# A change to a kernel

A Trainium2 kernel in Tile. Each change is traced through the code before it is run; then its result is given, and at the end why.

## The inputs

From the reference program:

~~~python
D_MODEL = 2048
BATCH = 1
SEQ = 256
DEPTH = 1
N_META = 16
POOL_WIDTH = D_MODEL // 2
POOL_WINDOWS = (2, 4, 8, 16)
N_POOL_GROUPS = len(POOL_WINDOWS)
POOL_GROUP_DIM = POOL_WIDTH // N_POOL_GROUPS
CONV_WIDTH = D_MODEL // 2
CONV_KERNEL = 31
D_FF = 4 * D_MODEL
IN_COLS = POOL_WIDTH + 2 * CONV_WIDTH + 2 * D_MODEL
RMS_EPS = 1e-6
LN_EPS = 1e-5
kernel_name = "hybrid_pool_conformer_gated_block"
_drawn_inputs = setup_inputs
def setup_inputs(seed: int = 0) -> dict:
    key = jax.random.key(seed)
    ks = jax.random.split(key, 24)
    f32 = jnp.float32
    n = lambda k, shape, s: jax.random.normal(k, shape, f32) * s
    gain = lambda k, shape: 1.0 + 0.05 * jax.random.normal(k, shape, f32)
    return {
        "x": jax.random.normal(ks[0], (BATCH, SEQ, D_MODEL), f32),
        "meta": n(ks[1], (N_META, D_MODEL), 1.0),
        "g_pre_mix": gain(ks[2], (DEPTH, D_MODEL)),
        "w_in": n(ks[3], (DEPTH, D_MODEL, IN_COLS), D_MODEL ** -0.5),
        "w_pool_grp": n(ks[4], (DEPTH, N_POOL_GROUPS, POOL_GROUP_DIM, POOL_GROUP_DIM), POOL_GROUP_DIM ** -0.5),
        "pool_scale": gain(ks[5], (DEPTH, POOL_WIDTH)),
        "w_pool_out": n(ks[6], (DEPTH, POOL_WIDTH, D_MODEL), POOL_WIDTH ** -0.5),
        "w_dw": n(ks[7], (DEPTH, CONV_KERNEL, CONV_WIDTH), CONV_KERNEL ** -0.5),
        "b_dw": n(ks[8], (DEPTH, CONV_WIDTH), 0.02),
        "conv_ln_g": gain(ks[9], (DEPTH, CONV_WIDTH)),
        "conv_ln_b": n(ks[10], (DEPTH, CONV_WIDTH), 0.02),
        "w_conv_out": n(ks[11], (DEPTH, CONV_WIDTH, D_MODEL), CONV_WIDTH ** -0.5),
        "w_o": n(ks[12], (DEPTH, D_MODEL, D_MODEL), D_MODEL ** -0.5),
        "g_post_mix": gain(ks[13], (DEPTH, D_MODEL)),
        "g_pre_mlp": gain(ks[14], (DEPTH, D_MODEL)),
        "w_up": n(ks[15], (DEPTH, D_MODEL, D_FF), D_MODEL ** -0.5),
        "w_down": n(ks[16], (DEPTH, D_FF, D_MODEL), D_FF ** -0.5),
        "g_post_mlp": gain(ks[17], (DEPTH, D_MODEL)),
    }
def setup_inputs(seed=0):
    import zlib
    import numpy as np
    out = dict(_drawn_inputs(seed))
    spreads = {}
    factors = {'b_dw': 3.682, 'conv_ln_b': 6.905}
    for name, (base, spread) in spreads.items():
        noise = np.random.default_rng([zlib.crc32(name.encode()), seed]).standard_normal(out[name].shape)
        drawn = base * np.exp(spread * noise) if base else spread * noise
        out[name] = __import__('jax').numpy.asarray(drawn.astype(out[name].dtype))
    for name, factor in factors.items():
        out[name] = (out[name] * factor).astype(out[name].dtype)
    return out
~~~

## The kernel

This version passes the check below. Parts that the changes do not touch are left out, as marked.

~~~python
from contextlib import ExitStack
import concourse.bass as bass
import concourse.tile as tile
from concourse import mybir
from concourse.masks import make_identity
from concourse._compat import with_exitstack
F32 = mybir.dt.float32
F32R = mybir.dt.float32r
AF = mybir.ActivationFunctionType
ALU = mybir.AluOpType
PSUM = bass.MemoryType.PSUM
P = 128
CK = 4
CW = 512
RMS_EPS = 1e-6
LN_EPS = 1e-5
@with_exitstack
def hybrid_block(ctx: ExitStack, tc: tile.TileContext, ins: dict, out: bass.AP):
    nc = tc.nc
    x = ins["x"][0]
    meta = ins["meta"]
    T, D = x.shape
    M = meta.shape[0]
    L = M + T
    NT = T // P
    KD = D // P
    w_in = ins["w_in"][0]
    w_grp = ins["w_pool_grp"][0]
    NG, GD, _ = w_grp.shape
    w_pool_out = ins["w_pool_out"][0]
    w_conv_out = ins["w_conv_out"][0]
    w_o = ins["w_o"][0]
    w_up = ins["w_up"][0]
    w_down = ins["w_down"][0]
    w_dw = ins["w_dw"][0]
    TAPS, CC = w_dw.shape
    PW = NG * GD
    KP = PW // P
    KC = CC // P
    FF = w_up.shape[1]
    PAD = TAPS - 1 - M
    assert PAD >= 0 and KP == KC == 8
    const = ctx.enter_context(tc.tile_pool(name="const", bufs=1))
    big = ctx.enter_context(tc.tile_pool(name="big", bufs=1))
    raws = ctx.enter_context(tc.tile_pool(name="raws", bufs=3))
    parts = ctx.enter_context(tc.tile_pool(name="parts", bufs=3))
    tmp = ctx.enter_context(tc.tile_pool(name="tmp", bufs=2))
    psA = ctx.enter_context(tc.tile_pool(name="psA", bufs=6, space=PSUM))
    psB = ctx.enter_context(tc.tile_pool(name="psB", bufs=2, space=PSUM))
    def f32(ap):
        return ap.bitcast(F32)
    def acc_tile(name):
        return psA.tile([P, CW], F32, tag="acc", name=name)
    def misc_tile(name):
# ... lines 55 to 70 stand in the diff
                 .rearrange("(k p) c -> p k c", p=P), shape) for kc in range(0, nk, ck)]
    NB = D // CW
    NP = FF // D
    G0 = PW + 2 * CC
    HALF = (2 * CK, CW // 2)
    HW_ = CW // 2
    stream = []
    for h in range(CC // HW_):
        for c0 in (PW, PW + CC):
            stream += columns(w_in, 0, KD, c0 + h * HW_, HALF)
    for h in range(PW // HW_):
        stream += columns(w_in, 0, KD, h * HW_, HALF)
    for h in range(2 * D // HW_):
        stream += columns(w_in, 0, KD, G0 + h * HW_, HALF)
    stream.append((w_grp.rearrange("g (k p) c -> p (g k) c", p=P), (NG * GD // P, GD)))
    for w, nk in ((w_pool_out, KP), (w_conv_out, KC)):
        for h in range(D // HW_):
# ... lines 88 to 93 stand in the diff
        for n in range(NB):
            stream += columns(w_down, i * KD, KD, n * CW)
    FIRST = KD // HALF[0]
    opened = []
    at = {"n": 0}
    def open_chunk():
# ... lines 100 to 109 stand in the diff
        for i in range(loads):
            sl = slice(i * rows // loads, (i + 1) * rows // loads)
            nc.sync.dma_start(raw[:, sl, :], src[:, sl, :])
        def piece(i):
            def f():
                sl = slice(i * k, (i + 1) * k)
                nc.scalar.copy(hi[:, sl, :], raw[:, sl, :])
                nc.vector.tensor_sub(lo[:, sl, :], raw[:, sl, :], f32(hi[:, sl, :]))
            return f
        opened.append((hi, lo, [piece(i) for i in range(pieces)]))
    def split_pieces(c):
        while opened[c][2]:
            opened[c][2].pop(0)()
    def fetch(ahead=2):
        for c in range(ahead + 1):
            if c == len(opened) and at["n"] < len(stream):
# ... lines 126 to 131 stand in the diff
    ones = const.tile([P, P], F32, name="ones")
    nc.gpsimd.memset(ones, 1.0)
    warm = const.tile([P, 1], F32, name="warm")
    def warm_up(func):
        nc.scalar.activation(warm, ones[:, 0:1], func)
    x_in = big.tile([P, NT, D], F32, tag="k8", bufs=2, name="x_in")
    m_in = big.tile([M, D], F32, tag="a", name="m_in")
    xv = x.rearrange("(t p) d -> p t d", p=P)
    XB = D // CW
    cols, n_cols = {}, 0
    for name in ("g_pre_mix", "pool_scale", "b_dw", "conv_ln_g", "conv_ln_b", "g_pre_mlp"):
        cols[name] = n_cols
        n_cols += ins[name].shape[1] // P
    vecs = const.tile([P, n_cols], F32, name="vecs")
    def load_rows(queue, *names):
        rows = const.tile([48, P], F32, name=f"rows_{names[0]}")
        n = 0
        for name in names:
            v = ins[name][0].rearrange("(k p) -> k p", p=P)
            queue.dma_start(rows[n:n + v.shape[0], :], v)
            n += v.shape[0]
        return rows, n, names[0]
    def rows_to_columns(rows, n, name):
        pv = misc_tile(f"pv_{name}")
        nc.tensor.transpose(pv[:, :n], rows[:n, :], ident[:n, :n])
        nc.vector.tensor_copy(vecs[:, cols[name]:cols[name] + n], pv[:, :n])
    def col(name, k):
        return vecs[:, cols[name] + k:cols[name] + k + 1]
    def load_x(b):
        sl = slice(b * CW, (b + 1) * CW)
        nc.sync.dma_start(x_in[:, :, sl], xv[:, :, sl])
    pre_rows = load_rows(nc.scalar, "g_pre_mix")
    nc.scalar.dma_start(m_in, meta)
    for b in range(XB):
        load_x(b)
        if b % 2 == 0:
            open_chunk()
    other_rows = load_rows(nc.gpsimd, "pool_scale", "b_dw", "conv_ln_g", "conv_ln_b", "g_pre_mlp")
    taps_in = big.tile([TAPS, CC], F32, tag="c", name="taps_in")
    nc.gpsimd.dma_start(taps_in, w_dw)
# ... lines 172 to 177 stand in the diff
        pt = acc_tile(f"xt_{k}")
        sl = slice(k * P, (k + 1) * P)
        nc.tensor.transpose(pt[:, 0:M], m_in[:, sl], ident[:M, :M])
        for t in range(NT):
            nc.tensor.transpose(pt[:, M + t * P:M + (t + 1) * P], x_in[:, t, sl], ident)
        nc.scalar.activation(u[:, k, 0, :], pt[:, :L], AF.Copy, scale=col("g_pre_mix", k))
        nc.vector.scalar_tensor_tensor(
            u[:, k, 1, :], pt[:, :L], col("g_pre_mix", k), f32(u[:, k, 0, :]),
            op0=ALU.mult, op1=ALU.subtract)
    def sq_tile(b, t):
        sl = slice(b * CW, (b + 1) * CW)
        junk = tmp.tile([P, CW], F32, tag="junk", bufs=1, name=f"sqx_{b}_{t}")
        src, n = (x_in[:, t, sl], P) if t < NT else (m_in[:, sl], M)
        nc.scalar.activation(junk[:n, :], src, AF.Square, accum_out=ssq[:n, t, b:b + 1])
    def newton(r, q, var):
        nc.vector.tensor_mul(q, r, r)
        nc.vector.tensor_mul(q, q, var)
        nc.vector.tensor_scalar(q, q, -0.5, 1.5, op0=ALU.mult, op1=ALU.add)
        nc.vector.tensor_mul(r, r, q)
    rb = const.tile([P, L], F32, name="rb")
    sc = {}
    def scale_roots():
        tot = tmp.tile([P, NT + 1], F32, tag="tot", name="tot0")
        nc.vector.reduce_sum(tot, ssq, axis=mybir.AxisListType.X)
# ... lines 202 to 207 stand in the diff
        for t in range(NT + 1):
            n = P if t < NT else M
            dg = tmp.tile([P, P], F32, tag="diag", bufs=3, name=f"diag_{t}")
            nc.vector.tensor_scalar_mul(dg[:n, :n], ident[:n, :n], r[:n, t:t + 1])
            sc["diag"].append(dg)
    def scale_rows():
        pb = misc_tile("pb")
        for t, lo_, n in [(NT, 0, M)] + [(t, M + t * P, P) for t in range(NT)]:
            nc.tensor.matmul(pb[:, lo_:lo_ + n], ones[:n, :], sc["diag"][t][:n, :n],
                             start=True, stop=True)
        nc.vector.tensor_copy(rb, pb[:, :L])
    def mm3(acc, hi, lo, act, k, cs, first, last):
        off = act.shape[3] - acc.shape[1]
        for n, (w, a) in enumerate(((hi, 0), (hi, 1), (lo, 0))):
            nc.tensor.matmul(acc, w[:, k[0], cs], act[:, k[1], a, off:],
                             start=first and n == 0, stop=last and n == 2)
    def mm2(acc, hi, lo, act, k, cs, first, last, ts=slice(0, T), begin=None):
        off = act.shape[3] - T
        ta = slice(off + ts.start, off + ts.stop)
        def high():
            nc.tensor.matmul(acc.rearrange("p (a t) -> p a t", a=2)[:, :, ts], hi[:, k[0], cs],
                             act[:, k[1], :, ta], start=first if begin is None else begin,
                             stop=last)
        def low():
            nc.tensor.matmul(acc[:, ts], lo[:, k[0], cs], act[:, k[1], 0, ta],
                             start=False, stop=False)
        for f in (low, high) if last else (high, low):
            f()
    def acc_tiles(name, n=CW // P):
        return [acc_tile(f"acc_{name}_{j}") for j in range(n)]
    def project(act, nk, evac, name, mm=mm2, width=CW, shape=HALF, fill=0.0):
        ck, cw = shape
        accs = [acc[:, :width] for acc in acc_tiles(name, cw // P)]
        for kc in range(nk // ck):
            hi, lo = fetch()
            for j, acc in enumerate(accs):
                for k in range(ck):
# ... lines 245 to 252 stand in the diff
        s = tmp.tile([P, T], F32, tag="sum", name=f"sum_{name}")
# ... lines 254 to 275 stand in the diff
        gv.append(v)
    def evac_g(j0):
        def f(j, acc):
# ... lines 279 to 287 stand in the diff
            c = first["split"] // HALF[0]
            if c == at["n"]:
                open_chunk()
            opened[c][2].pop(0)()
            first["split"] += 1
    first = {"split": 0}
    accs = [acc[:, :L] for acc in acc_tiles("v0", HW_ // P)]
    squares = [(b, t) for b in range(XB) for t in range(NT + 1)]
    LEAD = 3
    for k in range(-LEAD, KD):
        if k + LEAD < KD:
            x_tile(k + LEAD)
# ... lines 300 to 332 stand in the diff
        def f(j, acc):
# ... lines 334 to 340 stand in the diff
        return (sums[:, g * GK:KP, :], sums[:, KP + (g - 1) * GK:, :])[g % 2]
    def pool_items(g):
        w = 1 << g
        src = level(g - 1)[:, GK:, :] if g else z
        dst = level(g)
        lo_ = 2 * w - 1
        q0 = g * GK
        box = {}
        def add(q):
            def f():
                nc.vector.tensor_add(dst[:, q:q + GK, lo_:], src[:, q:q + GK, lo_:],
                                     src[:, q:q + GK, lo_ - w:L - w])
            return f
        def diff():
            box["dm"] = dm = tmp.tile([P, GK, T], F32, tag="junk", bufs=1, name=f"dm_{g}")
# ... lines 356 to 366 stand in the diff
    def sum_items(key, dst, src):
        def add4():
            nc.vector.tensor_add(dst()[:, 0:4, :], src()[:, 0:4, :], src()[:, 4:8, :])
        def add2():
            nc.vector.tensor_add(dst()[:, 0:2, :], dst()[:, 0:2, :], dst()[:, 2:4, :])
            nc.vector.tensor_add(dst()[:, 0, :], dst()[:, 0, :], dst()[:, 1, :])
        def across():
            ln[key] = ps = misc_tile(f"cs_{key}")
            nc.tensor.matmul(ps[:, :T], ones, dst()[:, 0, :], start=True, stop=True)
        return [(1.1, add4), (1.0, add2), LATER, (0, across)]
    def ln_start():
        ln["sq"] = big.tile([P, KC, T], F32, tag="a", name="sq")
    def ln_mean():
        ln["mean"] = mean = tmp.tile([P, T], F32, tag="v", bufs=5, name="mean")
        nc.vector.tensor_scalar_mul(mean, ln["m"][:, :T], 1.0 / CC)
    QW = 4
    def wide(ap):
        return ap[:, None, :].broadcast_to([P, QW, T])
    def ln_center(q):
# ... lines 386 to 418 stand in the diff
        for j in range(GK):
            q = g * GK + j
            acc = acc_tile(f"acc_grp_{q}")[:, :T]
# ... lines 422 to 430 stand in the diff
    def ln_items(q0):
        c = conv["c"][:, q0:q0 + QW, :]
# ... lines 433 to 459 stand in the diff
    def evac_conv(j0):
        def f(j, acc):
            s = tmp.tile([P, T], F32, tag="sum", name=f"conv_{j0 + j}")
            nc.vector.tensor_mul(s, acc, sg[1][:, j0 + j, :])
            nc.vector.tensor_add(s, s, sg[0][:, j0 + j, :])
            split(m, j0 + j, s)
# ... lines 466 to 474 stand in the diff
                                 start=kk == 0 and n == 0, stop=kk == nk - 1 and n == 2)
    def project_t(act, nk, evac, name):
        accs = acc_tiles(name, NT)
        for kc in range(nk // CK):
            hi, lo = fetch()
            for t, acc in enumerate(accs):
                block_t(acc, hi, lo, act, kc, nk, t)
                if kc == nk // CK - 1:
                    evac(t, acc)
    def project_t_but_two(act, nk, accs):
        n = nk // CK
        for kc in range(n - 2):
# ... lines 487 to 493 stand in the diff
    h1 = big.tile([P, NT, D], F32, tag="k8", bufs=2, name="h1")
    nc.gpsimd.dma_start(h1, xv)
    g_mix = big.tile([P, D], F32, tag="c", name="g_mix")
    nc.gpsimd.dma_start(g_mix, ins["g_post_mix"].broadcast_to([P, D]))
    g_mlp = big.tile([P, D], F32, tag="a", name="g_mlp")
    nc.gpsimd.dma_start(g_mlp, ins["g_post_mlp"].broadcast_to([P, D]))
    og = big.tile([P, NT, D], F32, tag="k8", bufs=2, name="og")
    class Norm:
        def __init__(self, name):
            self.ssq = const.tile([P, NT, NB], F32, name=f"ssq_{name}")
            self.v, self.q, self.r = (const.tile([P, NT, 1], F32, name=f"{n}_{name}")
                                      for n in "vqr")
        def start(self, t):
            nc.vector.reduce_sum(self.v[:, t], self.ssq[:, t, :NB - 1], axis=mybir.AxisListType.X)
            nc.vector.tensor_scalar(self.v[:, t], self.v[:, t], 1.0 / D, RMS_EPS,
                                    op0=ALU.mult, op1=ALU.add)
        def steps(self, t, times=None):
            v, q, r = self.v[:, t], self.q[:, t], self.r[:, t]
            def root():
                nc.vector.scalar_tensor_tensor(v, self.ssq[:, t, NB - 1:], 1.0 / D, v,
                                               op0=ALU.mult, op1=ALU.add)
                nc.scalar.activation(q, v, AF.Sqrt)
            def newton1():
                nc.vector.reciprocal(r, q)
                nc.vector.scalar_tensor_tensor(q, r, v, r, op0=ALU.mult, op1=ALU.mult)
            def newton2():
                nc.vector.tensor_scalar(q, q, -0.5, 1.5, op0=ALU.mult, op1=ALU.add)
            def newton3():
                if times is None:
                    nc.vector.tensor_mul(r, r, q)
                else:
                    nc.vector.scalar_tensor_tensor(r, r, times, q, op0=ALU.mult, op1=ALU.mult)
            return root, newton1, newton2, newton3
        def finish(self, t, times=None):
            for f in self.steps(t, times):
                f()
    norm1 = Norm("mix")
    norm3 = Norm("mlp")
    def square_of(src, norm, t, n, scale=1.0):
        junk = tmp.tile([P, CW], F32, tag="junk", bufs=1, name=f"sq_{norm}_{n}_{t}")
        nc.scalar.activation(junk, src, AF.Square, scale=scale, accum_out=norm[:, t, n:n + 1])
    def block(n):
        return slice(n * CW, (n + 1) * CW)
    def evac_o(n):
        def f(t, acc):
            square_of(acc, norm1.ssq, t, n)
            nc.vector.tensor_mul(og[:, t, block(n)], acc, g_mix[:, block(n)])
            if n == NB - 2:
                norm1.start(t)
        return f
    def residual(t, n):
        nc.vector.scalar_tensor_tensor(
            h1[:, t, block(n)], og[:, t, block(n)], norm1.r[:, t], h1[:, t, block(n)],
            op0=ALU.mult, op1=ALU.add)
    def m_of(k):
        return m[:, k, :, :]
# ... lines 550 to 574 stand in the diff
        def f(j, acc):
            s = halves(acc, f"up_{j0 + j}")
# ... lines 577 to 636 stand in the diff
            square_of(h1[:, t, block(n)], ssq2, t, n)
        return f
    def scale2():
# ... lines 640 to 646 stand in the diff
        sl = block(n)
        def f(t, acc):
            if i == 0:
                nc.vector.tensor_copy(F[:, t, sl], acc)
                return
            nc.vector.tensor_add(F[:, t, sl], F[:, t, sl], acc)
            if i < NP - 1:
                return
            square_of(F[:, t, sl], norm3.ssq, t, n, scale=r2[:, t:t + 1])
            nc.vector.tensor_mul(F[:, t, sl], F[:, t, sl], g_mlp[:, sl])
            if n == NB - 2:
                norm3.start(t)
            if n == NB - 1:
                norm3.finish(t, r2[:, t:t + 1])
                for q, (b0, b1) in enumerate(((0, 2), (2, 3), (3, 4))):
                    sl_ = slice(b0 * CW, b1 * CW)
                    nc.vector.scalar_tensor_tensor(
                        F[:, t, sl_], F[:, t, sl_], norm3.r[:, t], h1[:, t, sl_],
                        op0=ALU.mult, op1=ALU.add)
                    (nc.sync, nc.scalar)[q % 2].dma_start(ov[:, t, sl_], F[:, t, sl_])
        return f
    for i in range(NP):
        for h in range(1 if i == 0 else 0, NB):
            project(u2, KD, evac_up(h * CW // P), f"up{i}{h}", shape=(CK, CW), fill=1.0)
        for n in range(NB):
            evac = evac_down(i, n)
            if i < NP - 1 or n < NB - 1:
                project_t(f_of, KD, evac, f"dn{i}{n}")
                continue
            last_f = acc_tiles("f_last", NT)
            two = project_t_but_two(f_of, KD, last_f)
            for t in range(NT):
                project_t_two(f_of, KD, last_f, two, t)
                evac(t, last_f[t])
_INS = ["x", "meta", "g_pre_mix", "w_in", "w_pool_grp", "pool_scale", "w_pool_out", "w_dw",
        "b_dw", "conv_ln_g", "conv_ln_b", "w_conv_out", "w_o", "g_post_mix", "g_pre_mlp",
        "w_up", "w_down", "g_post_mlp"]
def kernel(**inputs):
    import numpy as _np
    import concourse.bacc as _bacc
# ... lines 687 to 699 left out
~~~

## The check

Each version is built for the chip and then run in the instruction-level simulator with its race detector on. The run must end, and the outputs must be finite and agree with the reference within bounds. A version can fail by a data race, a semaphore race, a deadlock, NaN or inf, wrong values, a read of memory that it has not written, or a refusal by the build. The simulator fills memory that was never written with NaN and refuses most reads of bytes that still belong to an earlier tile. Tile gives a tile its slot at its first write; tiles of one tag take their slots in the order in which the code first writes them, while other ready work may be reordered; a deadlock over slots is found when the kernel is built.

## Change 1, to the kernel above

~~~diff
--- before.py
+++ after.py
@@ -55,16 +55,29 @@
         return psB.tile([P, CW], F32, tag="misc", name=name)
     ctx.enter_context(tc.manual_schedule())
     pending = []
+    late = []
     LATER = (0, None)
+    FETCH = (0, late)
+    credit = {"us": 0.0}
+    def flush(n=0):
+        while len(late) > n:
+            late.pop(0)()
     def drain(us=None):
-        while pending and (us is None or us > pending[0][0] / 2):
-            cost, f = pending.pop(0)
-            if f is not None:
+        credit["us"] += us or 0.0
+        while pending and (us is None or credit["us"] >= pending[0][0]):
+            cost, f = pending[0]
+            if f is late and late:
+                if us is not None:
+                    break
+                flush()
+            pending.pop(0)
+            if callable(f):
                 f()
                 if us is not None:
-                    us -= cost
-            elif us is not None:
-                return
+                    credit["us"] -= cost
+            elif f is None and us is not None:
+                break
+        credit["us"] = min(credit["us"], pending[0][0]) if pending else 0.0
     def columns(w, k0, nk, c0, shape=(CK, CW)):
         ck, cw = shape
         return [(w[(k0 + kc) * P:(k0 + kc + ck) * P, c0:c0 + cw]
@@ -88,6 +101,7 @@
             stream += columns(w, 0, nk, h * HW_, HALF)
     for n in range(NB):
         stream += columns(w_o, 0, KD, n * CW)
+    spare = {len(stream) + 1: "s0", len(stream) + 2: "s1"}
     for i in range(NP):
         for h in range(NB):
             stream += columns(w_up, 0, KD, i * D + h * CW)
@@ -100,10 +114,14 @@
         n = at["n"]
         at["n"] += 1
         src, (rows, width) = stream[n]
-        raw, hi, lo = (
-            pool.tile([P, CK * CW], dt, tag=tag, name=f"{tag}_{n}")
-            .rearrange("p (k c) -> p k c", k=rows)
-            for pool, tag, dt in ((raws, "raw", F32), (parts, "hi", F32R), (parts, "lo", F32R)))
+        raw = raws.tile([P, CK * CW], F32, tag="raw", name=f"raw_{n}")
+        if n in spare:
+            both = big.tile([P, 2, CK * CW], F32R, tag=spare[n], name=f"parts_{n}")
+            hi, lo = both[:, 0, :], both[:, 1, :]
+        else:
+            hi, lo = (parts.tile([P, CK * CW], F32R, tag=tag, name=f"{tag}_{n}")
+                      for tag in ("hi", "lo"))
+        raw, hi, lo = (t.rearrange("p (k c) -> p k c", k=rows) for t in (raw, hi, lo))
         pieces = rows if n < FIRST + 1 else 1
         k = rows // pieces
         loads = 4 if n < FIRST else 1
@@ -126,6 +144,7 @@
                 open_chunk()
             if c < len(opened):
                 split_pieces(c)
+        flush()
         return opened.pop(0)[:2]
     ident = const.tile([P, P], F32, name="ident")
     make_identity(nc, ident)
@@ -172,6 +191,9 @@
     ssq = const.tile([P, NT + 1, XB], F32, name="ssq")
     nc.gpsimd.memset(ssq, 1.0)
     warm_up(AF.Sqrt)
+    idle = misc_tile("idle")
+    for _ in range(14):
+        nc.tensor.transpose(idle[:, :P], ident, ident)
     rows_to_columns(*pre_rows)
     u = big.tile([P, KD, 2, L], F32R, tag="um", name="u")
     def x_tile(k):
@@ -202,6 +224,7 @@
         nc.vector.tensor_scalar(tot, tot, 1.0 / D, RMS_EPS, op0=ALU.mult, op1=ALU.add)
         r, q = (tmp.tile([P, NT + 1], F32, tag="rs", bufs=5, name=f"rs_{n}_in") for n in "rq")
         nc.scalar.activation(q, tot, AF.Sqrt)
+        warm_up(AF.Sigmoid)
         nc.vector.reciprocal(r, q)
         newton(r, q, tot)
         sc["diag"] = []
@@ -245,8 +268,10 @@
                     kk = kc * ck + k
                     mm(acc, hi, lo, act, (k, kk), slice(j * P, (j + 1) * P), kk == 0, kk == nk - 1)
                 if kc == nk // ck - 1:
+                    flush(1)
                     evac(j, acc)
-            drain(fill)
+                if fill:
+                    drain(fill * P / cw)
     def halves(acc, name):
         t = tmp.tile([P, T], F32, tag="half", name=f"half_{name}")
         nc.scalar.copy(t, acc[:, :T])
@@ -254,22 +279,24 @@
         nc.vector.tensor_add(s, t, acc[:, T:])
         return s
     def split(dst, k, src):
-        nc.scalar.copy(dst[:, k, 0, :], src)
-        nc.vector.tensor_sub(dst[:, k, 1, :], src, f32(dst[:, k, 0, :]))
+        def f():
+            nc.scalar.copy(dst[:, k, 0, :], src)
+            nc.vector.tensor_sub(dst[:, k, 1, :], src, f32(dst[:, k, 0, :]))
+        late.append(f)
     taps = const.tile([P, KC, TAPS], F32, name="taps")
     conv = {}
     gv = []
     def conv_tile(q):
         def first():
-            nc.vector.tensor_scalar(conv["c"][:, q, :], conv["a"][:, q, 0:T], taps[:, q, 0:1],
-                                    col("b_dw", q), op0=ALU.mult, op1=ALU.add)
+            nc.scalar.activation(conv["c"][:, q, :], conv["a"][:, q, 0:T], AF.Identity,
+                                 scale=taps[:, q, 0:1], bias=col("b_dw", q))
         def tap(i):
             def f():
                 c = conv["c"][:, q, :]
                 nc.vector.scalar_tensor_tensor(c, conv["a"][:, q, i:i + T], taps[:, q, i:i + 1],
                                                c, op0=ALU.mult, op1=ALU.add)
             return f
-        return [(0.39, first)] + [(0.39, tap(i)) for i in range(1, TAPS)]
+        return [(0, first)] + [(0.39, tap(i)) for i in range(1, TAPS)]
     def evac_v(j, acc):
         v = tmp.tile([P, L], F32, tag="v", bufs=5, name=f"v_{j}")
         nc.vector.tensor_mul(v, acc[:, :L], rb)
@@ -279,9 +306,11 @@
             q = j0 + j
             g = tmp.tile([P, L], F32, tag="g", name=f"g_{q}")
             nc.vector.tensor_mul(g, acc[:, :L], rb)
-            nc.scalar.activation(g, g, AF.Sigmoid)
-            nc.vector.tensor_mul(conv["a"][:, q, PAD:], gv.pop(0), g)
-            pending.extend(conv_tile(q))
+            def gated():
+                nc.scalar.activation(g, g, AF.Sigmoid)
+                nc.vector.tensor_mul(conv["a"][:, q, PAD:], gv.pop(0), g)
+                pending.extend(conv_tile(q))
+            late.append(gated)
         return f
     def pieces_to(n):
         while first["split"] < min(n, (FIRST + 1) * HALF[0]):
@@ -300,33 +329,34 @@
         pieces_to(k + LEAD + 1 + max(k, 0) * 8 // KD)
         if k < 0:
             continue
-        for _ in range(1 if k >= 3 else 0):
-            if squares:
-                sq_tile(*squares.pop(0))
-        if k == KD - 1:
-            scale_roots()
+        if k >= HALF[0] and k % 2:
+            sq_tile(*squares.pop(0))
         for j, acc in enumerate(accs):
             mm3(acc, *opened[k // HALF[0]][:2], u, (k % HALF[0], k), slice(j * P, (j + 1) * P),
                 k == 0, k == KD - 1)
-    scale_rows()
     del opened[:FIRST]
-    for j, acc in enumerate(accs):
-        evac_v(j, acc)
-    rows_to_columns(*other_rows)
-    pt = misc_tile("taps_t")
-    for q in range(KC):
-        nc.tensor.transpose(pt[:, q * 32:q * 32 + TAPS], taps_in[:, q * P:(q + 1) * P],
-                            ident[:TAPS, :TAPS])
-    nc.vector.tensor_copy(
-        taps, pt[:, :KC * 32].rearrange("p (q t) -> p q t", t=32)[:, :, :TAPS])
-    warm_up(AF.Sigmoid)
-    conv["a"] = big.tile([P, KC, PAD + L], F32, tag="a", name="a")
-    nc.gpsimd.memset(conv["a"][:, :, :PAD], 0.0)
-    conv["c"] = big.tile([P, KC, T], F32, tag="c", name="c")
-    project(u, KD, evac_g(0), "g0", mm=mm3, width=L, fill=1.7)
+    for s_ in squares:
+        sq_tile(*s_)
+    def after_first():
+        scale_rows()
+        for j, acc in enumerate(accs):
+            evac_v(j, acc)
+    def tap_columns():
+        rows_to_columns(*other_rows)
+        pt = misc_tile("taps_t")
+        for q in range(KC):
+            nc.tensor.transpose(pt[:, q * 32:q * 32 + TAPS], taps_in[:, q * P:(q + 1) * P],
+                                ident[:TAPS, :TAPS])
+        nc.vector.tensor_copy(
+            taps, pt[:, :KC * 32].rearrange("p (q t) -> p q t", t=32)[:, :, :TAPS])
+        conv["a"] = big.tile([P, KC, PAD + L], F32, tag="a", name="a")
+        nc.gpsimd.memset(conv["a"][:, :, :PAD], 0.0)
+        conv["c"] = big.tile([P, KC, T], F32, tag="c", name="c")
+    pending += [(0, scale_roots), LATER, LATER, (0, after_first), LATER, (0, tap_columns)]
+    project(u, KD, evac_g(0), "g0", mm=mm3, width=L, fill=2.2)
     for h in range(1, CC // HW_):
-        project(u, KD, evac_v, f"v{h}", mm=mm3, width=L, fill=2.1)
-        project(u, KD, evac_g(h * HW_ // P), f"g{h}", mm=mm3, width=L, fill=1.7)
+        project(u, KD, evac_v, f"v{h}", mm=mm3, width=L, fill=2.5)
+        project(u, KD, evac_g(h * HW_ // P), f"g{h}", mm=mm3, width=L, fill=2.2)
     z = big.tile([P, KP, L], F32, tag="s1", name="z")
     GK = GD // P
     def evac_z(j0):
@@ -334,7 +364,7 @@
             nc.vector.tensor_mul(z[:, j0 + j, :], acc[:, :L], rb)
         return f
     for h in range(PW // HW_):
-        project(u, KD, evac_z(h * HW_ // P), f"z{h}", mm=mm3, width=L, fill=2.1)
+        project(u, KD, evac_z(h * HW_ // P), f"z{h}", mm=mm3, width=L, fill=2.5)
     d = big.tile([P, KP, 2, T], F32R, tag="k8", bufs=2, name="d")
     sums = big.tile([P, 2 * KP - GK, L], F32, tag="k8", bufs=2, name="sums")
     def level(g):
@@ -356,11 +386,11 @@
             nc.vector.scalar_tensor_tensor(
                 dm, dst[:, 0:GK, M:], 1.0 / (2 * w), z[:, q0:q0 + GK, M:],
                 op0=ALU.mult, op1=ALU.subtract)
-            nc.scalar.copy(d[:, q0:q0 + GK, 0, :], dm)
+            late.append(lambda: nc.scalar.copy(d[:, q0:q0 + GK, 0, :], dm))
         def low():
             nc.vector.tensor_sub(d[:, q0:q0 + GK, 1, :], box["dm"], f32(d[:, q0:q0 + GK, 0, :]))
         adds = [(0.65, add(q)) for q in range(0, KP - q0, GK)]
-        return adds[:1] + [(0.65, diff)] + (adds[1:] or [pending.pop(0)]) + [(0.65, low)]
+        return adds[:1] + [(0.65, diff)] + adds[1:] + [FETCH, (0.65, low)]
     pool = [item for g in range(NG) for item in pool_items(g)]
     pending[0:0] = pool
     ln = {}
@@ -386,33 +416,35 @@
         def f():
             c = conv["c"][:, q:q + QW, :]
             nc.vector.tensor_sub(c, c, wide(ln["mean"]))
-            nc.scalar.activation(ln["sq"][:, q:q + QW, :], c, AF.Square)
+            late.append(lambda: nc.scalar.activation(ln["sq"][:, q:q + QW, :], c, AF.Square))
         return f
     def ln_root():
         ln["var"], ln["r"], ln["q"] = (
             tmp.tile([P, T], F32, tag="v", bufs=5, name=f"ln_{n}") for n in ("var", "r", "q"))
         nc.vector.tensor_scalar(ln["var"], ln["v"][:, :T], 1.0 / CC, LN_EPS,
                                 op0=ALU.mult, op1=ALU.add)
-        nc.scalar.activation(ln["q"], ln["var"], AF.Sqrt)
-        warm_up(AF.Sigmoid)
+        def root():
+            nc.scalar.activation(ln["q"], ln["var"], AF.Sqrt)
+            warm_up(AF.Sigmoid)
+        late.append(root)
     def ln_newton():
         nc.vector.reciprocal(ln["r"], ln["q"])
         newton(ln["r"], ln["q"], ln["var"])
     pending += [(0, ln_start)] + sum_items("m", lambda: ln["sq"], lambda: conv["c"])
     pending += [(0.2, ln_mean)] + [(1.1, ln_center(q)) for q in range(0, KC, QW)]
-    pending += sum_items("v", lambda: ln["sq"], lambda: ln["sq"])
-    pending += [(0.2, ln_root), LATER, (1.8, ln_newton)]
+    pending += [FETCH] + sum_items("v", lambda: ln["sq"], lambda: ln["sq"])
+    pending += [(0.2, ln_root), FETCH, (1.8, ln_newton)]
     sg = [None, None]
     def evac_gate(b, j0):
         def f(j, acc):
             s = tmp.tile([P, T], F32, tag="sum", name=f"gate_{b}_{j0 + j}")
             nc.vector.tensor_mul(s, acc, rb[:, M:])
-            nc.scalar.activation(sg[b][:, j0 + j, :], s, AF.Sigmoid)
+            late.append(lambda: nc.scalar.activation(sg[b][:, j0 + j, :], s, AF.Sigmoid))
         return f
     for b in range(2):
         sg[b] = big.tile([P, KD, T], F32, tag=f"s{b}", name=f"sg{b}")
         for h in range(D // HW_):
-            project(u, KD, evac_gate(b, h * HW_ // P), f"gate{b}{h}", mm=mm3, width=T, fill=2.0)
+            project(u, KD, evac_gate(b, h * HW_ // P), f"gate{b}{h}", mm=mm3, width=T, fill=2.15)
     y = big.tile([P, KP, 2, T], F32R, tag="k8", bufs=2, name="y")
     hi, lo = fetch()
     for g in range(NG):
@@ -422,9 +454,9 @@
             for k in range(GK):
                 mm3(acc, hi, lo, d, (g * GK + k, g * GK + k), slice(j * P, (j + 1) * P),
                     k == 0, k == GK - 1)
-            s = tmp.tile([P, T], F32, tag="sum", name=f"grp_{q}")
-            nc.scalar.activation(s, acc, AF.Copy, scale=col("pool_scale", q))
-            split(y, q, s)
+            nc.scalar.activation(y[:, q, 0, :], acc, AF.Copy, scale=col("pool_scale", q))
+            nc.vector.scalar_tensor_tensor(y[:, q, 1, :], acc, col("pool_scale", q),
+                                           f32(y[:, q, 0, :]), op0=ALU.mult, op1=ALU.subtract)
     drain(2.0)
     def ln_out():
         ln["out"] = big.tile([P, KC, 2, T], F32R, tag="k8", bufs=2, name="s_act")
@@ -433,27 +465,30 @@
         sig = ln["sq"][:, q0:q0 + QW, :]
         def normed():
             nc.vector.tensor_mul(c, c, wide(ln["r"]))
-            for q in range(q0, q0 + QW):
-                g_b = dict(scale=col("conv_ln_g", q), bias=col("conv_ln_b", q))
-                nc.scalar.activation(ln["sq"][:, q, :], conv["c"][:, q, :], AF.Sigmoid, **g_b)
-                nc.scalar.activation(conv["c"][:, q, :], conv["c"][:, q, :], AF.Identity, **g_b)
+            def affine():
+                for q in range(q0, q0 + QW):
+                    g_b = dict(scale=col("conv_ln_g", q), bias=col("conv_ln_b", q))
+                    nc.scalar.activation(ln["sq"][:, q, :], conv["c"][:, q, :], AF.Sigmoid, **g_b)
+                    nc.scalar.activation(conv["c"][:, q, :], conv["c"][:, q, :], AF.Identity,
+                                         **g_b)
+            late.append(affine)
         def swish():
             nc.vector.tensor_mul(c, c, sig)
-            nc.scalar.copy(ln["out"][:, q0:q0 + QW, 0, :], c)
+            late.append(lambda: nc.scalar.copy(ln["out"][:, q0:q0 + QW, 0, :], c))
         def low():
             nc.vector.tensor_sub(ln["out"][:, q0:q0 + QW, 1, :], c,
                                  f32(ln["out"][:, q0:q0 + QW, 0, :]))
         return [(1.1, f) for f in (normed, swish, low)]
     def ln_act():
         a_, b_ = ln_items(0), ln_items(QW)
-        pending[0:0] = [a_[0], b_[0], a_[1], b_[1], a_[2], b_[2]]
+        pending[0:0] = [a_[0], b_[0], FETCH, a_[1], b_[1], FETCH, a_[2], b_[2]]
     pending += [(0, ln_out), (0, ln_act)]
     def evac_pool(j0):
         def f(j, acc):
             nc.vector.tensor_mul(sg[0][:, j0 + j, :], acc, sg[0][:, j0 + j, :])
         return f
     for h in range(D // HW_):
-        project(y, KP, evac_pool(h * HW_ // P), f"po{h}", mm=mm3, width=T, fill=2.0)
+        project(y, KP, evac_pool(h * HW_ // P), f"po{h}", mm=mm3, width=T, fill=2.4)
     drain()
     warm_up(AF.Sqrt)
     m = big.tile([P, KD, 2, T], F32R, tag="um", name="m")
@@ -466,9 +501,9 @@
         return f
     for h in range(D // HW_):
         project(ln["out"], KC, evac_conv(h * HW_ // P), f"co{h}", mm=mm3, width=T)
-    def block_t(acc, hi, lo, act, kc, nk, t):
+    def block_t(acc, hi, lo, act, kc, nk, t, ks=range(CK)):
         ts_ = slice(t * P, (t + 1) * P)
-        for k in range(CK):
+        for k in ks:
             kk = kc * CK + k
             for n, (a_, w_) in enumerate(((0, hi), (0, lo), (1, hi))):
                 nc.tensor.matmul(acc, act(kk)[:, a_, ts_], w_[:, k, :],
@@ -487,7 +522,7 @@
             hi, lo = fetch()
             for t, acc in enumerate(accs):
                 block_t(acc, hi, lo, act, kc, nk, t)
-        return [fetch(), fetch(0)]
+        return [fetch(), fetch(3)]
     def project_t_two(act, nk, accs, two, t):
         for i, (hi, lo) in enumerate(two):
             block_t(accs[t], hi, lo, act, nk // CK - 2 + i, nk, t)
@@ -550,25 +585,23 @@
     for n in range(NB - 1):
         project_t(m_of, KD, evac_o(n), f"o{n}")
     u2 = big.tile([P, KD, 2, T], F32R, tag="um", name="u2")
-    def transposes(t, b):
-        pt = misc_tile(f"ht_{t}_{b}")
-        for i in range(CK):
-            k = b * CK + i
-            nc.tensor.transpose(pt[:, i * P:(i + 1) * P], h1[:, t, k * P:(k + 1) * P], ident)
-        return pt
-    def u2_tile(t, b, pt, i):
-        k = b * CK + i
-        sl = slice(t * P, (t + 1) * P)
-        src = pt[:, i * P:(i + 1) * P]
-        nc.scalar.activation(u2[:, k, 0, sl], src, AF.Copy, scale=col("g_pre_mlp", k))
-        nc.vector.scalar_tensor_tensor(
-            u2[:, k, 1, sl], src, col("g_pre_mlp", k), f32(u2[:, k, 0, sl]),
-            op0=ALU.mult, op1=ALU.subtract)
-    def u2_block(t, b):
-        pt = transposes(t, b)
-        for i in range(CK):
-            u2_tile(t, b, pt, i)
-    f_act = [big.tile([P, KD // 2, 2, T], F32R, tag=f"s{b}", name=f"f_act{b}") for b in range(2)]
+    def u2_tiles(t0, n, k0, nk):
+        pt = misc_tile(f"ht_{t0}_{k0}").rearrange("p (k c) -> p k c", k=nk)
+        for i in range(nk):
+            for t in range(n):
+                nc.tensor.transpose(pt[:, i, t * P:(t + 1) * P],
+                                    h1[:, t0 + t, (k0 + i) * P:(k0 + i + 1) * P], ident)
+        sl = slice(t0 * P, (t0 + n) * P)
+        def high():
+            for i in range(nk):
+                nc.scalar.activation(u2[:, k0 + i, 0, sl], pt[:, i, :], AF.Copy,
+                                     scale=col("g_pre_mlp", k0 + i))
+        def low(i):
+            nc.vector.scalar_tensor_tensor(
+                u2[:, k0 + i, 1, sl], pt[:, i, :], col("g_pre_mlp", k0 + i),
+                f32(u2[:, k0 + i, 0, sl]), op0=ALU.mult, op1=ALU.subtract)
+        return high, low
+    f_act = []
     def f_of(k):
         return f_act[k // (KD // 2)][:, k % (KD // 2), :, :]
     def evac_up(j0):
@@ -577,60 +610,82 @@
             nc.vector.scalar_tensor_tensor(s, s, 0.0, s, op0=ALU.max, op1=ALU.mult)
             split(f_act[(j0 + j) // (KD // 2)], (j0 + j) % (KD // 2), s)
         return f
-    assert NT == 2 and NB == 4
+    assert NT == 2 and NB == 4 and CK == 4
     last_o = acc_tiles("o_last", NT)
     two = project_t_but_two(m_of, KD, last_o)
     project_t_two(m_of, KD, last_o, two, 0)
     evac_o(NB - 1)(0, last_o[0])
     norm1.finish(0)
-    for b in range(NB):
-        residual(0, b)
-    project_t_two(m_of, KD, last_o, two, 1)
-    pts = [transposes(0, b) for b in range(2)]
+    for n in range(NB):
+        residual(0, n)
+    block_t(last_o[1], *two[0], m_of, NB - 2, KD, 1)
+    block_t(last_o[1], *two[1], m_of, NB - 1, KD, 1, (0, 1))
+    high, low = u2_tiles(0, 1, 0, CK)
+    high()
+    for i in range(CK):
+        low(i)
+    block_t(last_o[1], *two[1], m_of, NB - 1, KD, 1, (2, 3))
     square_of(last_o[1], norm1.ssq, 1, NB - 1)
+    high, low = u2_tiles(0, 1, CK, CK)
+    nc.vector.tensor_mul(og[:, 1, block(NB - 1)], last_o[1], g_mix[:, block(NB - 1)])
     chain = norm1.steps(1)
     chain[0]()
-    nc.vector.tensor_mul(og[:, 1, block(NB - 1)], last_o[1], g_mix[:, block(NB - 1)])
-    u2_tile(0, 0, pts[0], 0)
-    chain[1]()
-    u2_tile(0, 0, pts[0], 1)
-    chain[2]()
-    u2_tile(0, 0, pts[0], 2)
-    chain[3]()
-    u2_tile(0, 0, pts[0], 3)
+    high()
+    for i, f in enumerate(chain[1:]):
+        f()
+        low(i)
     residual(1, 0)
+    low(CK - 1)
     residual(1, 1)
+    accs = acc_tiles("up00")
+    ups = [fetch(0) for _ in range(3)]
+    def up_first(kc, t, ks=range(CK)):
+        for k in ks:
+            for j, acc in enumerate(accs):
+                kk = kc * CK + k
+                mm2(acc, *ups[kc], u2, (k, kk), slice(j * P, (j + 1) * P), False, False,
+                    slice(t * P, (t + 1) * P), begin=t == 0 and kk == 0)
+    up_first(0, 0)
+    up_first(1, 0, (0, 1))
+    high, low = u2_tiles(1, 1, 0, CK)
+    high()
     for i in range(CK):
-        u2_tile(0, 1, pts[1], i)
-    accs = acc_tiles("up00")
-    hi, lo = fetch(0)
-    def up_first(t):
-        for k in range(CK):
-            for j, acc in enumerate(accs):
-                mm2(acc, hi, lo, u2, (k, k), slice(j * P, (j + 1) * P), False, False,
-                    slice(t * P, (t + 1) * P), begin=t == 0 and k == 0)
-    up_first(0)
-    u2_block(1, 0)
-    if True:
-        open_chunk()
-        split_pieces(0)
-    u2_block(1, 1)
+        low(i)
+    up_first(1, 0, (2, 3))
+    high, low = u2_tiles(1, 1, CK, CK)
+    high()
+    for i in range(CK):
+        low(i)
     residual(1, 2)
-    u2_block(0, 2)
     residual(1, 3)
-    u2_block(0, 3)
-    up_first(1)
-    u2_block(1, 2)
-    u2_block(1, 3)
-    ssq2 = const.tile([P, NT, NB], F32, name="ssq2")
-    for kc in range(1, NB):
-        hi, lo = fetch()
+    up_first(0, 1)
+    for k0 in (8, 10):
+        high, low = u2_tiles(0, NT, k0, 2)
+        high()
+        low(0)
+        low(1)
+    up_first(1, 1)
+    for k0 in (12, 14):
+        high, low = u2_tiles(0, NT, k0, 2)
+        high()
+        low(0)
+        low(1)
+    for kc in (2, 3):
+        hi, lo = ups[2] if kc == 2 else fetch()
+        if kc == 2:
+            open_chunk()
+            split_pieces(0)
         for j, acc in enumerate(accs):
             for k in range(CK):
                 kk = kc * CK + k
                 mm2(acc, hi, lo, u2, (k, kk), slice(j * P, (j + 1) * P), False, kk == KD - 1)
             if kc == NB - 1:
+                if not f_act:
+                    f_act += [big.tile([P, KD // 2, 2, T], F32R, tag=f"s{b}", name=f"f_act{b}")
+                              for b in range(2)]
+                flush(1)
                 evac_up(0)(j, acc)
+    ssq2 = const.tile([P, NT, NB], F32, name="ssq2")
     r2 = const.tile([P, NT], F32, name="r2")
     def square_h1(t, n):
         def f():
@@ -640,7 +695,7 @@
         nc.vector.reduce_sum(r2, ssq2, axis=mybir.AxisListType.X)
         nc.vector.tensor_scalar(r2, r2, 1.0 / D, RMS_EPS, op0=ALU.mult, op1=ALU.add)
         nc.vector.reciprocal(r2, r2)
-    pending += [(1, square_h1(t, n)) for t in range(NT) for n in range(NB)] + [LATER, (1, scale2)]
+    pending += [(1, square_h1(t, n)) for t in range(NT) for n in range(NB)] + [LATER, LATER, (1, scale2)]
     F = big.tile([P, NT, D], F32, tag="k8", bufs=2, name="F")
     ov = out[0].rearrange("(t p) d -> p t d", p=P)
     def evac_down(i, n):
~~~

### Trace

1. The hunks in order.
   - `drain`, `late`, `flush`, `FETCH`: a credit-based work list, plus a FIFO of deferred closures.
   - `spare` and `open_chunk`: two weight chunks take `big` tags `s0` and `s1`.
   - `fetch`: adds `flush()`.
   - `idle`: 14 transposes into a `psB` tile. `scale_roots`: adds a Sigmoid warm-up.
   - `project`: adds `flush(1)` before each evacuation and moves `drain` inside the `j` loop.
   - `split`, `evac_g`, `evac_gate`, and the pool and layer-norm items: ScalarE work is deferred to `late`. The first conv tap moves to ScalarE.
   - First phase: `scale_roots`, `after_first` (which holds `scale_rows` and `evac_v`) and `tap_columns` move into `pending`.
   - Group matmul: `y` is written straight from PSUM.
   - Tail: `block_t` takes `ks`, `fetch(3)` is used, `u2_tiles` replaces the block helpers, `f_act` is created later, and `scale2` gets a second `LATER`.

2. Spare chunks. Take U as the index of the first `w_up` chunk; `spare` is built after the `w_o` loop, so it names U+1 and U+2. Each `both` tile is 2·2048·4 = 16384 bytes, the same as `sg` (16·256·4). The last `sg` reads are in `evac_conv`, before any `w_o` matmul. `fetch(3)` opens U, U+1 and U+2 behind the last `w_o` chunk. `hi` and `lo` then hold two `w_o` chunks and U, which is three of three. U+3 is opened at `kc == 2` and takes the slot of `two[0]`, whose last reader `block_t(last_o[1], *two[0], ...)` comes earlier in the code. `f_act` first writes `s0` and `s1` after `ups[1]` and `ups[2]` have been read. This closes.

3. Warm-up transposes. `idle` is one of the two `psB` slots, written only by TensorE from `ident` and never read. `pv_g_pre_mix` takes the other slot. Closed.

4. Deferred reads of two-slot tags. For `sum` in `evac_gate`: is a third `sum` tile written before s_0's deferred Sigmoid? At j=0, `late` ends with s_0's closure. At j=1, `flush(1)` leaves at most one closure and the evacuation adds s_1. The full `flush()` in the next `fetch` pops s_0's closure, if it is still there, before a third `sum` tile is written. FIFO order holds with other items mixed in. The last closures run at the `flush()` of the next `fetch`, before `project_t` reads `m` or `f_act`. Closed.

5. Pool item order. `diff` defers the copy that writes `d[..., 0, :]`, and `low` reads it. `FETCH` stands between them: `if f is late and late` breaks until `late` is empty, or flushes in a full drain. So the copy is always emitted before `low`. The layer-norm items use the same guard. Closed.

6. First phase, where every evacuation depends on `rb`. Who writes `rb`, and when? Its only printed writer is `nc.vector.tensor_copy(rb, pb[:, :L])` in `scale_rows`. That was called directly before the `g0` projection; now it runs only from `after_first`, through
   `pending += [(0, scale_roots), LATER, LATER, (0, after_first), LATER, (0, tap_columns)]`.
   The next line is `project(u, KD, evac_g(0), "g0", mm=mm3, width=L, fill=2.2)`.

7. Trip counts in that `project`. KD = 2048/128 = 16 and `HALF` = (8, 256), so `nk // ck` = 2 values of `kc` and `cw // P` = 2 accumulators. `drain(fill * P / cw)` adds 2.2·128/256 = 1.1 and stands at the end of each `j` trip. The evacuation `evac(j, acc)` stands before it in the same trip, when `kc` is 1.

8. `drain` by hand, with all costs 0, so credit never blocks.
   - kc=0, j=0: `scale_roots` runs. The next item has `f is None`; it is popped, and `elif f is None and us is not None: break` ends the call.
   - kc=0, j=1: the head is the second `LATER`; it is popped and the call breaks. `after_first` stays in the list.
   - kc=1, j=0: matmuls, then `flush(1)` with `late` empty, then `evac_g(0)(0, acc)`, and only then `drain`, which would reach `after_first`.

   So `nc.vector.tensor_mul(g, acc[:, :L], rb)` for q=0 is emitted before `scale_rows`.

9. Could something else run `after_first` earlier? `fetch` calls `open_chunk`, `split_pieces` and `flush`; `flush` pops `late`, not `pending`. `late` is still empty here, because `scale_roots` defers nothing. No other `drain` call stands between the `pending +=` line and this `project`. Could `rb` have been filled before? `rb = const.tile([P, L], F32, name="rb")` only declares it; `scale_roots` writes `tot`, `r`, `q` and the diagonals. The suspicion stands: VectorE reads a tile that nothing has written. Tile's dependency tracking orders a read after earlier writes only, so the later `tensor_copy` cannot supply it.

10. The rest of that phase. `gated` for q=0 is appended at kc=1, j=0. The drain at the end of that trip runs `after_first`, so `gv` fills, and breaks at the third `LATER`. At j=1, `flush(1)` leaves that one closure, and `rb` is now written. The following drain runs `tap_columns`, so `conv["a"]` exists before the next `fetch` flushes `gated`. Only the q=0 gate meets the gap.

11. Group matmul. `y[:, q, 0, :]` is a ScalarE copy from PSUM, and the low part is VectorE with one PSUM tensor, one SBUF tensor and a `[P, 1]` scalar. The Trainium skill's PSUM page allows a VectorE instruction at most one PSUM tensor input, and does not count pointer scalars. Legal.

12. Tail, tag `um`. `m` and `u2` share one slot of `big`. The first `high()` writes `u2` before `block_t(..., (2, 3))`, which still reads `m`, is emitted. Does this lock? That block needs only `m`, `two[1]` and TensorE's own earlier work: the transposes of `h1` into a free `psB` slot. It needs nothing from the stalled ScalarE or VectorE work. So `m` can be released and `u2` follows. No real cycle appears; how `manual_schedule` treats it is not printed, so a build deadlock stays possible but unproved.

13. Tail coverage. `u2_tiles` writes k 0–7 for t0, k 0–7 for t1, then pairs 8, 10, 12 and 14 for both. Residuals for each block precede their transposes. `chain[1:]` pairs three steps with `low(0..2)`, and `low(CK - 1)` follows. `up_first` starts a bank only at `t == 0 and kk == 0`. By the skill's PSUM page that clears the bank's bits, so the first t1 matmul overwrites. `last_o` (2) and `up00` (4) fill the six `acc` slots. The doubled `LATER` before `scale2` delays `r2`, which is used only at the last `i`. Closed.

14. Weighing. The read of `rb` in the first `evac_g` comes before its only writer in emission order, on every schedule, early in the kernel. The `um` overlap is only possible. The forecast is a refused read of never-written memory; NaN reaching the result is the less likely form of the same fault.

Verdict before the run: it reads memory that it has not written, or goes out of bounds (chance of passing: 4 in 100).

### Result

The version read memory that it had not written, or went out of bounds.

~~~text
RuntimeError: Attempt to read data for sbuf tensor rb_140 (id: 23) accessed memory that's uninitialized
~~~

## Trying a fix

Step 8 of the trace found this fault. The tile `rb_140` in the message is `rb`: two `LATER` items hold `after_first` past the drain at kc=0, j=1, so the first `evac_g` reads `rb` unwritten. One `LATER` fewer puts `scale_rows` before it and keeps the deferral.

~~~diff
--- before.py
+++ after.py
@@ -353,5 +353,5 @@
         nc.gpsimd.memset(conv["a"][:, :, :PAD], 0.0)
         conv["c"] = big.tile([P, KC, T], F32, tag="c", name="c")
-    pending += [(0, scale_roots), LATER, LATER, (0, after_first), LATER, (0, tap_columns)]
+    pending += [(0, scale_roots), LATER, (0, after_first), LATER, (0, tap_columns)]
     project(u, KD, evac_g(0), "g0", mm=mm3, width=L, fill=2.2)
     for h in range(1, CC // HW_):
~~~

`after_first` now runs in the drain at kc=0, j=1, so `rb` and `gv` are filled before any gate evacuation. `tap_columns` follows at kc=1, j=0, before the next `fetch` flushes `gated`. The `acc` tag holds four of six slots. The remaining risk lies in the tail, where `u2` is first written in code before the last read of `m` under tag `um`; per-engine order shows no cycle there, so passing is likelier. Chance of passing: 77 in 100.

The patched version passed the check.

The run confirms that one `LATER` fewer lets the check pass; no chip ran the patched version. The patch cures the fault: `after_first` is emitted in the drain at kc=0, j=1, before any gate evacuation. It gives up one stop, that is, one accumulator's matmuls between `scale_roots` and `after_first`, and keeps the rest of the change. The tail under tag `um` also built and ran. The printed lines show no other place to mend.

## Why change 1 failed

The deciding rule comes from the code (work is emitted in `drain` order) and from the message (a read of unwritten bytes is refused). The old code called `scale_rows()` outright, ahead of the first evacuations and of this projection.

A chip would be harmed: by the code, nothing puts the row scale into `rb` before that multiply, so the gate of `q` = 0 would use whatever bytes lie there (not run).

The trace in hindsight. Steps 6 to 9 decided it and hold: the count of two drains before the first `evac_g`, and the lack of any other writer or drain. Step 2 errs in a detail: the plain `fetch()` before `fetch(3)` already opens U as its third chunk, so `fetch(3)` opens only U+1 and U+2; the count of three `hi` and `lo` slots still holds. Step 6 is loose in "directly before": the `evac_v` calls and the tap setup stood between `scale_rows()` and the `g0` projection. Step 9 rests on printed code, since the listing and the diff together show `fetch` and `open_chunk` whole and neither touches `pending`; the message bears it out. Step 14 left NaN open as a less likely form; the message settles that the refused read came first. The doubt in step 12 about the shared `um` slot is settled for the check: the patched version differs only in the `pending` line, keeps that tail, and builds and runs.

To carry over. When a direct call that fills a tile is moved into a work list emptied in steps, count the drain calls and stop markers up to the first reader, and note whether the drain stands before or after that reader within its trip.
